# A change to a kernel

A Trainium2 kernel in raw Bass. Each change is traced through the code before it is run; then its result is given, and at the end why.

## The inputs

From the reference program:

~~~python
D_MODEL = 1024
BATCH = 1
SEQ = 512
DEPTH = 2
HEAD_DIM = 64
N_HEADS_A = 8
N_HEADS_B = 8
WIDTH_A = N_HEADS_A * HEAD_DIM
WIDTH_B = N_HEADS_B * HEAD_DIM
DILATED_CONFIGS = ((128, 1), (512, 4), (2048, 16))
SEG = 128
Q_BLOCK = 128
RET_HEADS = 4
RET_QK_DIM = D_MODEL // RET_HEADS
RET_V_DIM = 2 * D_MODEL // RET_HEADS
RET_CHUNK = 128
MLP_HIDDEN = 4 * D_MODEL
RMS_EPS = 1e-6
GN_EPS = 1e-6
EVEN_IN = 3 * WIDTH_A + 3 * WIDTH_B + N_HEADS_B
ODD_IN = 6 * D_MODEL
N_EVEN = (DEPTH + 1) // 2
N_ODD = DEPTH // 2
kernel_name = "hybrid_dilated_fox_retention_trunk"
_drawn_inputs = setup_inputs
def setup_inputs(seed: int = 0) -> dict:
    key = jax.random.key(seed)
    ks = jax.random.split(key, 12)
    f32 = jnp.float32
    out_scale = (2.0 * DEPTH) ** -0.5
    def dense(k, shape, fan_in, scale=1.0):
        return jax.random.normal(k, shape, f32) * (scale * fan_in ** -0.5)
    return {
        "x": jax.random.normal(ks[0], (BATCH, SEQ, D_MODEL), f32),
        "norm_mix_g": 1.0 + 0.02 * jax.random.normal(ks[1], (DEPTH, D_MODEL), f32),
        "norm_ffn_g": 1.0 + 0.02 * jax.random.normal(ks[2], (DEPTH, D_MODEL), f32),
        "even_w_in": dense(ks[3], (N_EVEN, D_MODEL, EVEN_IN), D_MODEL),
        "even_b_f": 2.0 + 0.5 * jax.random.normal(ks[4], (N_EVEN, N_HEADS_B), f32),
        "even_w_out": dense(ks[5], (N_EVEN, WIDTH_A + WIDTH_B, D_MODEL), WIDTH_A + WIDTH_B, out_scale),
        "odd_w_in": dense(ks[6], (N_ODD, D_MODEL, ODD_IN), D_MODEL),
        "odd_w_out": dense(ks[7], (N_ODD, 2 * D_MODEL, D_MODEL), 2 * D_MODEL, out_scale),
        "ffn_w_in": dense(ks[8], (DEPTH, D_MODEL, MLP_HIDDEN), D_MODEL),
        "ffn_w_out": dense(ks[9], (DEPTH, MLP_HIDDEN, D_MODEL), MLP_HIDDEN, out_scale),
        "final_g": 1.0 + 0.02 * jax.random.normal(ks[10], (D_MODEL,), f32),
    }
def setup_inputs(seed=0):
    import zlib
    import numpy as np
    out = dict(_drawn_inputs(seed))
    spreads = {}
    factors = {'norm_mix_g': 3.677, 'norm_ffn_g': 3.289, 'final_g': 2.927}
    for name, (base, spread) in spreads.items():
        noise = np.random.default_rng([zlib.crc32(name.encode()), seed]).standard_normal(out[name].shape)
        drawn = base * np.exp(spread * noise) if base else spread * noise
        out[name] = jnp.asarray(drawn.astype(out[name].dtype))
    for name, factor in factors.items():
        out[name] = (out[name] * factor).astype(out[name].dtype)
    return out
~~~

## The kernel

This version passes the check below. Parts that the changes do not touch are left out, as marked.

~~~python
from contextlib import ExitStack
import numpy as np
import concourse.bass as bass
from concourse import mybir
F32 = mybir.dt.float32
F32R = mybir.dt.float32r
BF16 = mybir.dt.bfloat16
F16 = mybir.dt.float16
ALU = mybir.AluOpType
ACT = mybir.ActivationFunctionType
P = 128
S = 512
D = 1024
TT = S // P
KT = D // P
HD = 64
WA = 512
NHEAD = 16
NFOX = 8
# ... lines 20 to 24 left out
NEG = -1e30
# ... lines 26 to 34 left out
PRODUCTS = ((0, True, (-1, 6), (-1, 2), (1, 0), False),
# ... lines 36 to 65 left out
TILES = {}
# ... lines 67 to 84 left out
        _loads[load_tile(_key)] += 2 if _section[0] == "qk" else 1
# ... lines 86 to 121 left out
    return TILES["qk", n][tile], slice(256 * cols, 256 * cols + 256)
# ... lines 123 to 134 left out
FIRST_X, FIRST_Z, FIRST_Y = 2, 0, 4
# ... lines 136 to 138 left out
E_PANELS = [("v", 0), ("qk", 0), ("qk", 1), ("qk", 2), ("v", 1), ("qk", 3), ("out", 0), ("out", 1)]
GATE_JOB = 4
# ... lines 141 to 143 left out
def e_first_job(n):
    return 4 * n + (1 if n >= 1 else 0)
def e_job_of(pair, which):
    panel = {0: 1, 1: 2, 2: 3, 3: 5}[pair // 2]
    return e_first_job(panel) + 2 * (pair % 2) + which
def e_lev(job):
    return e_aev(job) - (4 if job < e_first_job(4) else 8)
def e_aev(job):
    return job + 1 if job < GATE_JOB else job
STEPS = {7: [(0, None, None, None)],
         8: [(1, 0, None, None)],
         9: [(2, 1, 0, None)],
         10: [(3, 2, 1, None)],
         11: [(4, 3, 2, 0)],
# ... lines 158 to 174 stand in the diff
UNITS = ((3,), (2,), (1, 0))
ORDER = (3, 2, 1, 0)
OFF = {3: 0, 2: 512, 1: 896, 0: 1152}
# ... lines 178 to 183 stand in the diff
    return {27: 2, 28: 3}.get(j, j % 2)
def value_order(h):
    return (3, 2, 1, 0) if h % 2 else (0, 1, 2, 3)
def trunk(nc, x_in, norm_mix_g, norm_ffn_g, even_w_in, even_b_f, even_w_out, odd_w_in, odd_w_out,
# ... lines 188 to 196 left out
    with ExitStack() as ctx:
        def sb(name, shape, dt=F32):
            return ctx.enter_context(nc.sbuf_tensor(name, shape, dt))
        def sem(name):
            return ctx.enter_context(nc.semaphore(name))
# ... lines 202 to 206 left out
        h_at = nc.sbuf_base
        hT = [sb(f"hT_{part}", [P, KT, S], F32R) for part in ("hi", "lo")]
        arena_r_at = nc.sbuf_base
        arena_r = sb("arena_r", [P, 16, S], F32R)
        gain_at = nc.sbuf_base
        gain = sb("gain", [P, D])
        arena_at = nc.sbuf_base
        arena = sb("arena", [P, 10752])
        x_q = nc.alloc_sbuf_tensor_at("x_q", [P, TT * D], F32R, offset=x_at)
        arena_q = nc.alloc_sbuf_tensor_at("arena_q", [P, 10752], F32R, offset=arena_at)
# ... lines 217 to 226 stand in the diff
        ident = sb("ident", [P, P])
        causal = sb("causal", [P, P])
# ... lines 229 to 235 stand in the diff
        half_neg = sb("half_neg", [P, 1])
        gn_stats = sb("gn_stats", [P, 4, 6])
        gn_mv = sb("gn_mv", [P, 4, 2])
        gn_var = sb("gn_var", [P, 4])
        gn_rstd = sb("gn_rstd", [P, 4])
# ... lines 241 to 243 left out
        k_stack = arena_q[:, 2048:4096].rearrange("p (s h n) -> p s h n", s=2, h=2)
        k_lo = [part.rearrange("p (h n) -> p h n", h=2) for part in (x_q[:, 3 * D:4 * D], gain_q[:, :])]
        ROWS = (slice(0, HD), slice(HD, P))
        prob = arena[:, 4096:6656].rearrange("p (s n) -> p s n", s=2)
# ... lines 248 to 256 stand in the diff
        xn = arena[:, 4096:6144].rearrange("p (s n) -> p s n", s=2)
        junk = arena[:, 6656:7680]
        xn_start = h_f[:, 4096:6144].rearrange("p (s n) -> p s n", s=2)
        junk_start = arena[:, 8192:9216]
# ... lines 261 to 271 left out
        def a_blocks(stage):
            first, second = hf[:, 0:4], hf[:, 4:8]
# ... lines 274 to 293 left out
        def residual_part(i, t):
            rows, cols = PRODUCTS[i][4]
            return x[:, 2 * rows + t, 512 * cols:512 * cols + 512]
        def out_part_of(i, t):
            rows, cols = PRODUCTS[i][4]
# ... lines 299 to 315 left out
        QK_SUMS = {h: {"X": (2, 3), "Y": 0, "Z": 1} if h == 2 else {"X": (0, 1), "Y": 2, "Z": 3} for h in range(1, RH)}
# ... lines 317 to 325 left out
        rv_parts = [arena_q[:, o:o + 2048].rearrange("p (t n) -> p t n", t=TT) for o in (4096, 6144)]
        rv_f = arena[:, 6144:8192].rearrange("p (t n) -> p t n", t=TT)
        ATT_OFF = (0, 512, 896, 1152)
        QK_BANK = (2, 3, 0, 1)
        oT = [arena_r[:, 0:8, :], arena_r[:, 8:16, :]]
# ... lines 331 to 341 stand in the diff
        job_done = sem("job_done")
        aev = sem("aev")
        lev = sem("lev")
        last_key = sem("last_key")
        dev = sem("dev")
        x_landed = [sem(f"x_landed{t}") for t in range(TT)]
# ... lines 348 to 353 left out
        mask_made = sem("mask_made")
# ... lines 355 to 388 left out
        bias_landed = [sem(f"bias_landed{i}") for i in range(2)]
        score_done = sem("score_done")
        logit_ready = sem("logit_ready")
        prob_ready = sem("prob_ready")
# ... lines 393 to 398 stand in the diff
        o_summed = sem("o_summed")
        pv_done = sem("pv_done")
        rden_ready = sem("rden_ready")
        o_norm = sem("o_norm")
        oT_done = sem("oT_done")
        oT_hi = sem("oT_hi")
        oT_lo = sem("oT_lo")
# ... lines 406 to 408 left out
        t_made = {v: [sem(f"t_made_{v}_{half}") for half in range(2)] for v in (T1, T2, T3, T4)}
# ... lines 410 to 455 left out
        block = ctx.enter_context(nc.Block())
        @block.sync
        def _(sp):
            def load_x(t):
                sp.dma_start(x[:, t, :], x_tiles[t]).then_inc(x_landed[t], 16)
            def quarter(n, c, srcs):
# ... lines 462 to 465 left out
                for e, src in enumerate(srcs):
                    dst = raw[:, c, e, :]
                    if len(src.shape) == 3:
                        dst = dst.rearrange("p (w n) -> p w n", w=2)
# ... lines 470 to 486 left out
            first = e_panel(0)
# ... lines 488 to 494 left out
            with nc.allow_non_contiguous_dma(reason="eight biases, one a partition"):
                for dst, src in ((causal[:, :], c_causal), (delta, c_delta), (lncount, c_lncount),
                                 (bias_f[:, :], even_b_f.rearrange("a f -> f a"))):
                    sp.dma_start(dst, src).then_inc(const_landed, 16)
            sp.dma_start(wf[:, :, :], w_even[:, 6 * WA:6 * WA + NFOX].rearrange("(k p) n -> p k n", p=P)
                         ).then_inc(wf_landed, 16)
# ... lines 501 to 522 stand in the diff
            def split_done(key, half):
                sp.wait_ge(m_lo, split_count(*key, half))
            def added_by(section, values, half):
                for value in values:
                    sp.wait_ge(t_made[value][half], SUM_COUNT[section, value])
            def tile_free(key, half):
                kind, n, part = key
                if (kind, n) == ("mlp", 0):
                    tile = load_tile(key)
                    if tile < 2:
                        sp.wait_ge(lo_split, 4 * (PAN_O - 1) + 2 * tile + half + 1)
                    else:
                        sp.wait_ge(job_done, JOB_O - 4)
# ... lines 536 to 551 left out
            def block_in(key):
# ... lines 553 to 555 left out
                for half in range(2):
                    tile_free(key, half)
                    dst = raws[tile][:, 1024 * half:1024 * half + 1024].rearrange("p (k n) -> p k n", k=2)
# ... lines 559 to 590 left out
        def _(pe):
# ... lines 592 to 717 left out
            pe.transpose(bank[0][:, 0:KT], gain_rows, ident[0:KT, 0:KT]).then_inc(gain_turned, 1)
# ... lines 719 to 726 left out
            def scores_unit(h, u):
                q = 3 * h + u
                ready = ((4 * h - 1), 4 * h, 4 * h + 1)[u]
# ... lines 730 to 736 stand in the diff
                if h == 0 and u == 0:
                    pe.wait_ge(k_zeros, 4)
                for tb in UNITS[u]:
                    n = P * (tb + 1)
                    tokens = slice(P * tb, P * tb + P)
                    pe.matmul(dst[:, col:col + n], q_stack[:, st, head, tokens], k_stack[:, st, head, 0:n],
                              start=True, stop=False)
                    mm = pe.matmul(dst[:, col:col + n], q_stack[:, st, head, tokens], k_lo[st][:, head, 0:n],
# ... lines 745 to 747 left out
            def gather_values(h):
                if h:
# ... lines 750 to 761 stand in the diff
                            mm = pe.matmul(pv[:, 256 * tb + HD:256 * tb + 3 * HD], lo, v_parts[:, s, h % 8, HD:3 * HD],
                                           start=False, stop=(s == tb), skip_group_check=True)
                mm.then_inc(pv_done, 1)
            def turn_output(pair):
                pe.wait_ge(o_norm, pair + 1)
# ... lines 767 to 773 stand in the diff
                w, t = (n + 1) % 2, (j - e_first_job(6)) % 4
                for k in ks:
                    if t == 0 and k % 2 == 0:
                        pe.wait_ge(lo_split, 4 * n + k // 2 + 1)
                    if j == e_first_job(6):
                        pe.wait_ge(oT_lo, k + 1)
# ... lines 780 to 784 left out
            def e_job_free(j):
                if j < 2:
                    return
                p = {29: 25, 30: 26}.get(j, j - 2)
                if p == GATE_JOB:
                    pe.wait_ge(dev, 1)
# ... lines 791 to 797 stand in the diff
                b = c // 2
                for a, w in passes:
# ... lines 800 to 845 left out
            def k_tile(j, k):
                n = (j - 1) // 4
                q, w = j - e_first_job(n), (n + 1) % 2
                if n >= 6:
                    if k == 0 and j < 27:
                        e_job_free(j)
                    if k == 0 and j >= 27:
                        pe.wait_ge(logit_ready, 4 * NHEAD - (2 if j == 27 else 0))
# ... lines 854 to 857 left out
                if E_PANELS[n][0] == "v":
                    project(j, k, lambda k, a: hT[a][:, k, P * q:P * q + P], lambda k, b: panel_part(w, b, k))
                else:
# ... lines 861 to 872 stand in the diff
                    k_tile(j, k)
                    for n in range(i * pieces // len(jobs_k), (i + 1) * pieces // len(jobs_k)):
                        attention(*steps[n // 10], n % 10)
# ... lines 876 to 888 stand in the diff
                e_job_free(j)
                out_part(j, range(KT))
# ... lines 891 to 897 left out
            def qk_part(h, q, part, tokens, waits):
                use = USE["qk", h, part]
                first = QK_BANK[q]
                for k in range(4):
                    if waits:
                        w_ready(use, k)
                    for i, (a, b) in enumerate(PASSES):
                        stat = w_slots[use_slot(use)][:, a, k, P * q:P * q + P]
                        if tokens is None:
                            mov, dst = h_ops[:, part:part + 3:2, b, k, :], bank[first][:, :].rearrange("p (t n) -> p t n", t=2)
                        else:
                            mov, dst = h_ops[:, part + 2 * tokens, b, k, :], bank[first][:, 256 * tokens:256 * tokens + 256]
# ... lines 910 to 1098 left out
        def _(act):
            def split(n, c, slot, first_job=None):
                if first_job is not None:
                    act.wait_ge(job_done, first_job)
                act.wait_ge(raw_landed[c], 32 * n + 32)
                nc.scalar.activation(panel_quarter(slot, 0, c), raw[:, c], ACT.Copy).then_inc(hi_split, 1)
# ... lines 1105 to 1193 left out
                use, (tile, cols) = USE["qk", n, i // 2], qk_source(n, value)
# ... lines 1195 to 1203 left out
                        act.wait_ge(m_landed[2 * tile + half], LANDED["qk", n, QK_LOAD[value]])
# ... lines 1205 to 1371 left out
            nc.scalar.activation(wf_stack[:, :, 0:32].rearrange("p k (a n) -> p k a n", a=4),
                                 wf.rearrange("p k (a n) -> p k a n", a=1).to_broadcast([P, KT, 4, NFOX]),
                                 ACT.Copy).then_inc(wf_hi, 1)
            def exps(h, tbs):
                for tb in tbs:
                    c = ORDER.index(tb)
                    act.wait_ge(logit_ready, 4 * h + c + 1)
                    n = P * (tb + 1)
                    v = prob[:, h % 2, OFF[tb]:OFF[tb] + n]
                    pair, k = h // 2, 2 * tb + h % 2
                    nc.scalar.activation(v, v, ACT.Exp, bias=negmax[:, h % 2, c:c + 1], scale=-1.0,
# ... lines 1383 to 1418 stand in the diff
                        value_second(3 if n == 1 else j - 1)
                    if kind == "v":
                        act.wait_ge(job_done, j + 1)
                        if i == 0:
                            act.wait_ge(xn_ready, min(q + 1, 3))
                        if i == 1:
                            act.wait_ge(pv_done, 8)
                        nc.scalar.activation(v_parts[:, q, :, HD:2 * HD], bank[e_bank(j)][:, :].rearrange("p (h n) -> p h n", h=NFOX),
                                             ACT.Copy).then_inc(aev, 1)
                    if kind == "qk":
                        pair, which = 2 * i + q // 2, q % 2
                        act.wait_ge(job_done, j + 1)
                        if pair >= 2:
                            act.wait_ge(score_done, 6 * (pair - 1))
                        st, src = pair % 2, bank[j % 2]
                        for head, own in enumerate(ROWS):
                            if which == 0:
# ... lines 1436 to 1442 stand in the diff
                        last.then_inc(aev, 1)
# ... lines 1444 to 1450 stand in the diff
                                         ).then_inc(gate_low, 1)
                    act.wait_ge(gate_abs, 1)
                    nc.scalar.activation(gate[:, 2, :], gate[:, 1, :], ACT.Exp, scale=-1.0).then_inc(gate_exp, 1)
# ... lines 1454 to 1461 left out
            def qk_copy(h, n):
                sums, value = QK_SUMS[h], (B11, T1, T2)[n]
                if n == 1:
                    act.wait_ge(p_done, product_done(("qk", h, value)))
                    nc.scalar.activation(qf[:, 1, :, HIGH], bank[sums["Y"]][:, :].rearrange("p (k n) -> p k n", k=2),
                                         ACT.Copy).then_inc(qk_copied[1], 1)
                    return
                for m in range(2):
                    act.wait_ge(p_done, product_done(("qk", h, value), m))
                    nc.scalar.activation(qf[:, n // 2, m, LOW], bank[sums["X"][m]][:, 0:256], ACT.Copy,
                                         scale=-1.0 if n else 1.0).then_inc(qk_copied[n], 1)
            def qk_part_hi(h, part):
                act.wait_ge(qk_summed, 4 * (h - 1) + (1, 2, 4)[part])
                w, tokens = ((0, LOW), (1, LOW), (1, HIGH))[part]
                nc.scalar.activation(rq_parts[:, 0, w, :, tokens], qf[:, w, :, tokens], ACT.Copy).then_inc(qk_hi, 1)
# ... lines 1477 to 1492 left out
            def r_scale(h, t):
# ... lines 1494 to 1496 left out
                nc.scalar.activation(y_sb[:, t, :], y_sb[:, t, :], ACT.Copy,
                                     scale=gn_rstd[:, t:t + 1]).then_inc(y_ready, 1)
# ... lines 1499 to 1650 left out
        def _(dve):
            def split(n, c, slot):
                dve.wait_ge(hi_split, 4 * n + c + 1)
                nc.vector.tensor_tensor(panel_quarter(slot, 1, c), raw[:, c], panel_quarter(slot, 0, c).bitcast(F32),
                                        ALU.subtract).then_inc(lo_split, 1)
# ... lines 1656 to 1750 left out
            def first_normed(t, half):
# ... lines 1752 to 1756 left out
                done = xn_half if half == 0 else xn_ready
                nc.vector.scalar_tensor_tensor(out=xn[:, t % 2, c], in0=x[:, t, c], scalar=rstd[:, t:t + 1],
                                               in1=bank[2 + half][:, :], op0=ALU.mult, op1=ALU.mult).then_inc(done, 1)
# ... lines 1760 to 1781 left out
            hT_parts(0, 3)
            dve.wait_ge(const_landed, 16 * 4)
# ... lines 1784 to 1804 stand in the diff
                col = 0
# ... lines 1806 to 1884 stand in the diff
                for q in range(4):
                    j = e_first_job(n) + q
# ... lines 1887 to 1895 stand in the diff
                        split(n + 1, q, n % 2)
                    if kind == "v":
                        value_rest_of(j)
                    if kind == "qk":
                        pair, which = 2 * i + q // 2, q % 2
                        dve.wait_ge(aev, e_aev(j))
                        st, src = pair % 2, bank[j % 2]
                        for head, own in enumerate(ROWS):
                            if which == 0:
                                last = nc.vector.scalar_tensor_tensor(
                                    out=q_stack[ROWS[1 - head], st, head, :], in0=src[own, :], scalar=HD ** -0.5,
                                    in1=q_stack[own, st, head, :].bitcast(F32), op0=ALU.mult, op1=ALU.subtract)
                            else:
                                last = nc.vector.tensor_tensor(k_lo[st][own, head, :], src[own, :],
                                                               k_stack[own, st, head, :].bitcast(F32), ALU.subtract)
                        last.then_inc(lev, 1)
# ... lines 1912 to 2140 left out
                use, (tile, cols) = USE["qk", n, i // 2], qk_source(n, value)
# ... lines 2142 to 2461 left out
        def _(pool):
            nc.gpsimd.memset(arena[:, 10496:10752], 0.0).then_inc(zeros_made, 1)
            nc.gpsimd.memset(half_neg[:, :], -0.5).then_inc(half_made, 1)
            def load_gain(norm):
# ... lines 2466 to 2470 left out
                pool.dma_start(gain[:, :], gains[norm].to_broadcast([P, D])).then_inc(gain_landed, 16)
# ... lines 2472 to 2478 left out
            pool.wait_ge(xn_ready, 4)
            for n, (st, head) in enumerate(((0, 0), (0, 1), (1, 0), (1, 1))):
                nc.gpsimd.memset(k_lo[st][ROWS[1 - head], head, :].bitcast(F32), 0.0).then_inc(k_zeros, 1)
# ... lines 2482 to 2488 stand in the diff
                    pool.wait_ge(logit_ready, 4 * (h - 1))
                if h >= 8:
                    pool.dma_start(table[:, h % 2, :], negc_dram[h - 8:h - 7, :].to_broadcast([P, S])
                                   ).then_inc(bias_landed[h % 2], 16)
                    return
                nc.gpsimd.tensor_scalar(table[:, h % 2, :], delta, -(2.0 ** -(h + 1)), None,
                                        ALU.mult).then_inc(table_tmp, 1)
                pool.wait_ge(table_tmp, h + 1)
                nc.gpsimd.tensor_tensor(table[:, h % 2, :], table[:, h % 2, :], lncount,
                                        ALU.add).then_inc(table_ready, 1)
            def split_lo(n, c):
                pool.wait_ge(hi_split, 4 * n + c + 1)
# ... lines 2501 to 2506 stand in the diff
            bias_table(0)
            split_lo(2, 0)
            bias_table(1)
            pool.wait_ge(negc_ready, 1)
            pool.dma_start(negc_dram, negc).then_inc(negc_saved, 16)
            split_lo(2, 1)
# ... lines 2513 to 2547 stand in the diff
                part = slice(1024 * half, 1024 * half + 1024)
                pool.dma_start(raws[dst][:, part], raws[src][:, part], accum_op=ALU.add).then_inc(t_made[value][half], 16)
            def add_columns(n, value, half, dst, src):
                (to, to_cols), (of, of_cols) = qk_source(n, dst), qk_source(n, src)
                k = slice(2 * half, 2 * half + 2)
                to, of = (raws[tile].rearrange("p (k n) -> p k n", k=4)[:, k, cols] for tile, cols in ((to, to_cols), (of, of_cols)))
                pool.dma_start(to, of, accum_op=ALU.add).then_inc(t_made[value][half], 16)
# ... lines 2555 to 2577 left out
            def weight_sum(kind, n, value):
                first, third, second, fourth = TILES[kind, n]
# ... lines 2580 to 2595 left out
            def weight_sums(layer):
                norm, first = 2 * layer + 1, 2 * CHUNKS * layer
# ... lines 2598 to 2654 left out
    causal = np.where(np.arange(P)[None, :] > p, NEG, 0.0).astype(np.float32)
# ... lines 2656 to 2678 left out
~~~

## The check

Each version is built for the chip and then run in the instruction-level simulator with its race detector on. The run must end, and the outputs must be finite and agree with the reference within bounds. A version can fail by a data race, a semaphore race, a deadlock, NaN or inf, wrong values, a read of memory that it has not written, or a refusal by the build. The simulator fills memory that was never written with NaN and refuses most reads of bytes that still belong to an earlier tile.

## Change 1, to the kernel above

~~~diff
--- before.py
+++ after.py
@@ -158,17 +158,18 @@
          12: [(5, 4, 3, None)],
          13: [(6, 5, 4, 1)],
          14: [(7, 6, 5, None)],
-         15: [(None, 7, 6, 2)],
-         16: [(None, None, 7, None)],
-         17: [(None, None, None, 3)],
-         18: [(8, None, None, None)],
-         19: [(9, 8, None, None)],
-         21: [(10, 9, 8, None)],
-         22: [(11, 10, 9, None)],
-         23: [(12, 11, 10, 4)],
-         24: [(13, 12, 11, None), (14, 13, 12, 5), (15, 14, 13, None)]}
+         15: [(8, 7, 6, 2)],
+         16: [(9, 8, 7, None)],
+         17: [(10, 9, None, 3)],
+         18: [(11, 10, None, None)],
+         21: [(None, None, 8, None)],
+         22: [(12, 11, 9, None)],
+         23: [(13, 12, 10, 4)],
+         24: [(14, 13, 11, None), (15, 14, 12, 5)]}
 LAST_KEY = 24
-TAIL = [(None, 15, 14, 6), (None, None, 15, None), (None, None, None, 7)]
+TAIL = [(None, 15, 13, None), (None, None, 14, 6), (None, None, 15, None), (None, None, None, 7)]
+OWN = (13, 15)
+COPIED_PAIRS = 6
 EARLY_KT = 6
 WARM_UP = 9
 P_SCALE = 2.0 ** 14
@@ -178,6 +179,14 @@
 UNIT_BLOCKS = (4, 3, 3)
 UNIT_AT = (0, 8 * P, 14 * P)
 POOL_PANELS = range(2, 7)
+def same_parts_before(h):
+    if h == 0 or h == 8 or h in OWN:
+        return None
+    return h - 1 if h < 8 else h - 2
+def early_split(j):
+    return j - 1 in STEPS and STEPS[j - 1][0][0] is not None and j < LAST_KEY
+def landed_count(h):
+    return OWN.index(h) + 1 if h in OWN else h + 1 - sum(own < h for own in OWN)
 def value_count(j):
     return j if j < 4 else j - 13
 def out_bank(j):
@@ -217,10 +226,16 @@
         arena_f = nc.alloc_sbuf_tensor_at("arena_f", [P, KT * NFOX], F32, offset=arena_r_at)
         gain_q = nc.alloc_sbuf_tensor_at("gain_q", [P, D], F32R, offset=gain_at)
         v_parts = nc.alloc_sbuf_tensor_at("v_parts", [P, TT, NFOX, 3 * HD], BF16, offset=x_at)
-        v_rest = nc.alloc_sbuf_tensor_at("v_rest", [P, S], F32, offset=arena_r_at + 15 * S * 4)
-        p_parts = [nc.alloc_sbuf_tensor_at("p_parts_a", [P, 20 * P], F16, offset=arena_r_at + 12 * S * 4),
-                   nc.alloc_sbuf_tensor_at("p_parts_f", [P, 20 * P], F16, offset=arena_at + 8960 * 4)]
-        p_turned = nc.alloc_sbuf_tensor_at("p_turned", [P, 20 * P], F16, offset=arena_at + 6656 * 4)
+        v_rest = [nc.alloc_sbuf_tensor_at("v_rest_a", [P, S], F32, offset=arena_r_at + 12 * S * 4),
+                  nc.alloc_sbuf_tensor_at("v_rest_f", [P, S], F32, offset=arena_at + 10240 * 4)]
+        first_block = nc.alloc_sbuf_tensor_at("first_block", [P, P], F32, offset=arena_r_at + 6 * S * 4)
+        o_odd = nc.alloc_sbuf_tensor_at("o_odd", [P, S], F32, offset=arena_r_at + 7 * S * 4)
+        parts_r = nc.alloc_sbuf_tensor_at("parts_r", [P, 20 * P], F16, offset=arena_r_at + 13 * S * 4)
+        parts_f = nc.alloc_sbuf_tensor_at("parts_f", [P, 20 * P], F16, offset=arena_at + 8960 * 4)
+        parts_own = [nc.alloc_sbuf_tensor_at(f"parts_own{i}", [P, 20 * P], F16, offset=h_at + i * 5120) for i in range(2)]
+        turned_main = nc.alloc_sbuf_tensor_at("turned_main", [P, 20 * P], F16, offset=arena_at + 6656 * 4)
+        turned_own = [nc.alloc_sbuf_tensor_at(f"turned_own{i}", [P, 20 * P], F16, offset=h_at + (2 + i) * 5120)
+                      for i in range(2)]
         w_slots.append(nc.alloc_sbuf_tensor_at("w_raw", [P, 2, 4, 512], F32R, offset=raw_at + 4 * 4096))
         h_ops = nc.alloc_sbuf_tensor_at("h_ops", [P, 8, 2, 4, 256], F32R, offset=h_at)
         h_f = nc.alloc_sbuf_tensor_at("h_f", [P, 16384], F32, offset=h_at)
@@ -229,7 +244,7 @@
         bias_f = sb("bias_f", [NFOX, 1])
         negmax = sb("negmax", [P, 2, 4])
         den = sb("den", [P, 2, 8])
-        rden = sb("rden", [P, 8])
+        rden = sb("rden", [P, 2, 8])
         ssum = sb("ssum", [P, 5])
         var = sb("var", [P, 4])
         rstd = sb("rstd", [P, 4])
@@ -248,9 +263,9 @@
         table = arena[:, 7936:8960].rearrange("p (s n) -> p s n", s=2)
         delta = arena[:, 8960:9472]
         lncount = arena[:, 9472:9984]
-        o_sb = arena[:, 10240:10752]
+        o_sb = [arena[:, 10240:10752], o_odd[:, :]]
         gate = arena[0:NFOX, 4096:6144].rearrange("p (s n) -> p s n", s=4)
-        negc = o_sb[0:NFOX, :]
+        negc = o_sb[0][0:NFOX, :]
         zeros = arena[:, 10496:10752].bitcast(BF16)
         gain_rows = arena[0:KT, 6144:6272]
         gain_cols = arena[:, 6272:6280]
@@ -331,11 +346,19 @@
         bank = [ctx.enter_context(nc.psum_tensor(f"bank{i}", [P, 512], F32)) for i in range(5)]
         pv = ctx.enter_context(nc.psum_tensor("pv", [P, 1024], F32))
         bank += [pv[:, 0:512], pv[:, 512:1024], ctx.enter_context(nc.psum_tensor("bank7", [P, 512], F32))]
+        def parts_of(h):
+            if h in OWN:
+                return parts_own[OWN.index(h)]
+            return parts_f if h >= 8 and h % 2 == 0 else parts_r
+        def turned_of(h):
+            return turned_own[OWN.index(h)] if h in OWN else turned_main
+        def landed(h, u):
+            return (p_own if h in OWN else p_landed)[u], 16 * landed_count(h)
         def hi_of(h, u):
-            return p_parts[h // 8][:, UNIT_AT[u]:UNIT_AT[u] + P * UNIT_BLOCKS[u]]
+            return parts_of(h)[:, UNIT_AT[u]:UNIT_AT[u] + P * UNIT_BLOCKS[u]]
         def lo_of(h, u):
             o = UNIT_AT[u] + P * UNIT_BLOCKS[u]
-            return p_parts[h // 8][:, o:o + P * UNIT_BLOCKS[u]]
+            return parts_of(h)[:, o:o + P * UNIT_BLOCKS[u]]
         raw_landed = [sem(f"raw_landed{c}") for c in range(4)]
         hi_split = sem("hi_split")
         lo_split = sem("lo_split")
@@ -393,6 +416,8 @@
         p_hi = sem("p_hi")
         p_lo = sem("p_lo")
         p_landed = [sem(f"p_landed{u}") for u in range(3)]
+        p_own = [sem(f"p_own{u}") for u in range(3)]
+        key_copied = sem("key_copied")
         value_rest = sem("value_rest")
         value_mid = sem("value_mid")
         value_last = sem("value_last")
@@ -501,22 +526,32 @@
             def turn_parts(h):
                 for u in range(3):
                     sp.wait_ge(p_lo, 3 * h + u + 1)
-                    if h and u == 0:
-                        sp.wait_ge(pv_done, h)
+                    if u == 0 and h:
+                        sp.wait_ge(pv_done, {13: 12, 14: 13, 15: 14}.get(h, h))
                     o, n = UNIT_AT[u], 2 * UNIT_BLOCKS[u]
-                    sp.dma_start_transpose(p_turned[:, o:o + P * n].rearrange("p (k n) -> p k n", n=P),
-                                           p_parts[h // 8][:, o:o + P * n]).then_inc(p_landed[u], 16)
+                    sp.dma_start_transpose(turned_of(h)[:, o:o + P * n].rearrange("p (k n) -> p k n", n=P),
+                                           parts_of(h)[:, o:o + P * n]).then_inc(landed(h, u)[0], 16)
+            def copy_keys(pair):
+                sp.wait_ge(aev, e_aev(e_job_of(pair, 1)))
+                for head, own in enumerate(ROWS):
+                    sp.dma_start(k_stack[ROWS[1 - head], pair % 2, head, :].bitcast(F32),
+                                 k_stack[own, pair % 2, head, :].bitcast(F32)).then_inc(key_copied, 16)
+            def turn_next(steps):
+                for h, g, v, _ in steps:
+                    if (h, g) == (1, 0):
+                        turn_parts(0)
+                    if v is not None and v + 1 < NHEAD:
+                        turn_parts(v + 1)
             panel(1, e_panel(1))
             panel(2, e_panel(2))
             for n in range(1, 6):
                 for q in range(4):
+                    j = e_first_job(n) + q
                     quarter(n + 2, q, e_panel(n + 2)[2 * q:2 * q + 2])
-                    for _, g, _, _ in STEPS.get(e_first_job(n) + q, []):
-                        if g is not None:
-                            turn_parts(g)
-            for _, g, _, _ in TAIL:
-                if g is not None:
-                    turn_parts(g)
+                    if E_PANELS[n][0] == "qk" and q % 2 and 2 * E_PANELS[n][1] + q // 2 < COPIED_PAIRS:
+                        copy_keys(2 * E_PANELS[n][1] + q // 2)
+                    turn_next(STEPS.get(j, []))
+            turn_next(TAIL)
             sp.wait_ge(pv_done, NHEAD)
             for t in range(TT):
                 load_x(t)
@@ -730,7 +765,9 @@
                 if ready > 0:
                     pe.wait_ge(logit_ready, ready)
                 if u == 0:
-                    pe.wait_ge(lev, e_lev(e_job_of(h // 2, 1)))
+                    pe.wait_ge(lev, e_lev(e_job_of(h // 2, 1)) + (h == NHEAD - 1))
+                    if h // 2 < COPIED_PAIRS:
+                        pe.wait_ge(key_copied, 32 * (h // 2 + 1))
                 dst = bank[2 + q % 2]
                 col = 0
                 head, st = h % 2, (h // 2) % 2
@@ -750,12 +787,12 @@
                     pe.wait_ge(o_summed, h)
                 pe.wait_ge(value_last, 4 if h < 8 else 8)
                 for u in range(3):
-                    pe.wait_ge(p_landed[u], 16 * (h + 1))
+                    pe.wait_ge(*landed(h, u))
                     block = UNIT_AT[u]
                     for tb in UNITS[u]:
                         for s in range(tb + 1):
-                            hi = p_turned[:, block:block + P]
-                            lo = p_turned[:, block + P * UNIT_BLOCKS[u]:block + P * UNIT_BLOCKS[u] + P]
+                            hi = turned_of(h)[:, block:block + P]
+                            lo = turned_of(h)[:, block + P * UNIT_BLOCKS[u]:block + P * UNIT_BLOCKS[u] + P]
                             block += P
                             pe.matmul(pv[:, 256 * tb:256 * tb + 3 * HD], hi, v_parts[:, s, h % 8, :],
                                       start=(s == 0), stop=False, skip_group_check=True)
@@ -767,7 +804,7 @@
                 if pair:
                     pe.wait_ge(oT_lo, pair)
                 for t in range(TT):
-                    mm = pe.transpose(bank[7][:, P * t:P * t + P], o_sb[:, P * t:P * t + P], ident[:, :])
+                    mm = pe.transpose(bank[7][:, P * t:P * t + P], o_sb[pair % 2][:, P * t:P * t + P], ident[:, :])
                 mm.then_inc(oT_done, 1)
             def out_part(j, ks):
                 n = 6 + (j - e_first_job(6)) // 4
@@ -791,7 +828,7 @@
                 elif p < 4 or 17 <= p < 21:
                     pe.wait_ge(value_rest, value_count(p) + 1)
                 elif p < 25:
-                    pe.wait_ge(lev, e_lev(p))
+                    pe.wait_ge(lev, e_lev(p) + (p == LAST_KEY))
                 else:
                     pe.wait_ge(dev, 1 + p - 24)
             def value_part(q, c, passes=PASSES):
@@ -861,12 +898,12 @@
                     c = 256 * (q % 2) + P * (q // 2)
                     project(j, k, lambda k, a: panel_part(w, a, k)[:, c:c + P], lambda k, b: hT[b][:, k, :])
             def attention(h, g, v, pair, n):
-                if n == 0 and pair is not None:
-                    turn_output(pair)
+                if n == (0 if h == 14 else 1) and v is not None:
+                    gather_values(v)
                 if n in (0, 3, 6) and h is not None:
                     scores_unit(h, n // 3)
-                if n == 1 and v is not None:
-                    gather_values(v)
+                if n == 5 and pair is not None:
+                    turn_output(pair)
             def beside(steps, jobs_k):
                 pieces = 10 * len(steps)
                 for i, (j, k) in enumerate(jobs_k):
@@ -876,13 +913,12 @@
             for j in range(GATE_JOB + 1, 25):
                 beside(STEPS.get(j - 1, []), [(j, k) for k in range(KT)])
             last = STEPS[24]
-            beside(last[0:1], [(25, 0), (25, 1), (25, 2)])
-            beside(last[1:2], [(25, 3), (25, 4), (26, 0), (26, 1), (26, 2), (26, 3)])
-            beside(last[2:3], [(26, 4), (25, 5)])
-            beside(TAIL[0:1], [(26, 5), (27, 0), (27, 1), (27, 2), (27, 3), (27, 4)])
-            beside(TAIL[1:2], [(27, 5), (28, 0), (28, 1)])
-            beside(TAIL[2:3], [(28, 2), (28, 3)])
-            beside([], [(28, 4), (28, 5)])
+            beside(last[0:1], [(25, 0), (25, 1), (25, 2), (25, 3)])
+            beside(last[1:2], [(25, 4), (26, 0), (26, 1), (26, 2), (26, 3)])
+            beside(TAIL[0:1], [(26, 4), (25, 5), (26, 5), (27, 0), (27, 1), (27, 2)])
+            beside(TAIL[1:2], [(27, 3), (27, 4), (27, 5), (28, 0), (28, 1), (28, 2)])
+            beside(TAIL[2:3], [(28, 3), (28, 4)])
+            beside(TAIL[3:4], [(28, 5)])
             for j in range(25, 29):
                 out_part(j, range(EARLY_KT, KT))
             for j in range(29, 33):
@@ -1383,36 +1419,43 @@
                                          accum_out=den[:, pair % 2, k:k + 1]).then_inc(prob_ready, 1)
             def output_hi(pair):
                 act.wait_ge(oT_done, pair + 1)
-                nc.scalar.activation(oT[0][:, pair, :], bank[7][:, :], ACT.Copy).then_inc(oT_hi, 1)
+                nc.scalar.activation(oT[0][:, pair, :], bank[7][:, :], ACT.Copy, scale=P_SCALE ** -1).then_inc(oT_hi, 1)
             def parts_hi(g, u):
                 act.wait_ge(prob_ready, 4 * g + (1, 2, 4)[u])
-                if g:
-                    act.wait_ge(p_landed[u], 16 * g)
+                if same_parts_before(g) is not None:
+                    act.wait_ge(*landed(same_parts_before(g), u))
                 o, n = OFF[UNITS[u][0]], P * UNIT_BLOCKS[u]
                 nc.scalar.activation(hi_of(g, u), prob[:, g % 2, o:o + n], ACT.Copy, scale=P_SCALE).then_inc(p_hi, 1)
-            def step(h, g, v, pair):
+            def step(h, g, v, pair, next_split=None):
                 for u in range(3):
                     if g is not None:
                         parts_hi(g, u)
                 if h is not None:
                     exps(h, UNITS[0])
+                if next_split is not None:
+                    split_for(next_split)
+                if h is not None:
+                    exps(h, UNITS[1])
                 if pair is not None:
                     output_hi(pair)
-                for u in (1, 2):
-                    if h is not None:
-                        exps(h, UNITS[u])
+                if h is not None:
+                    exps(h, UNITS[2])
+            def split_for(j):
+                n = (j - 1) // 4 if j > GATE_JOB else 0
+                q = j - e_first_job(n)
+                split(n + 1, q, n % 2, e_first_job(n) if q == 0 else None)
             def value_second(j):
                 q = value_count(j) % 4
                 act.wait_ge(value_rest, value_count(j) + 1)
-                nc.scalar.activation(v_parts[:, q, :, 2 * HD:3 * HD], v_rest.rearrange("p (h n) -> p h n", h=NFOX),
+                nc.scalar.activation(v_parts[:, q, :, 2 * HD:3 * HD], v_rest[j // 17].rearrange("p (h n) -> p h n", h=NFOX),
                                      ACT.Copy).then_inc(value_mid, 1)
             for n, (kind, i) in enumerate(E_PANELS):
                 for q in range(4):
                     j = e_first_job(n) + q
-                    if j == LAST_KEY:
+                    if j == LAST_KEY or early_split(j):
                         pass
                     elif n < 7:
-                        split(n + 1, q, n % 2, e_first_job(n) if q == 0 else None)
+                        split_for(j)
                     elif q < 2:
                         w_hi(0, 0, q)
                     if kind == "v" and q or n in (1, 5) and q == 0:
@@ -1436,7 +1479,7 @@
                                 last = nc.scalar.activation(q_stack[own, st, head, :], src[own, :], ACT.Copy,
                                                             scale=HD ** -0.5)
                             else:
-                                for rows in ROWS:
+                                for rows in ROWS if pair >= COPIED_PAIRS else (own,):
                                     last = nc.scalar.activation(k_stack[rows, st, head, :], src[own, :], ACT.Copy)
                                 if j == LAST_KEY and head == 0:
                                     last.then_inc(last_key, 1)
@@ -1444,7 +1487,7 @@
                         if j == LAST_KEY:
                             split(n + 1, q, n % 2)
                     for st in STEPS.get(j, []):
-                        step(*st)
+                        step(*st, j + 1 if early_split(j + 1) else None)
                 if n == 0:
                     act.wait_ge(job_done, GATE_JOB + 1)
                     nc.scalar.activation(gate[:, 2, :], bank[GATE_JOB % 2][32:GATE_COLS, :], ACT.Copy
@@ -1784,21 +1827,12 @@
             dve.wait_ge(wf_hi, 1)
             nc.vector.tensor_tensor(wf_stack[:, :, 32:GATE_COLS], wf, wf_stack[:, :, 0:NFOX].bitcast(F32),
                                     ALU.subtract).then_inc(wf_lo, 1)
-            def mask(h, tb):
-                if tb == TT - 1:
-                    dve.wait_ge(bias_landed[h % 2], 16 * ((h - 8) // 2 + 1))
-                else:
-                    dve.wait_ge(logit_ready, 4 * h + TT - 1 - tb)
-                own = table[:, h % 2, P * tb:P * tb + P]
-                nc.vector.tensor_tensor(own, own, causal[:, :], ALU.add).then_inc(mask_made, 1)
             def logits(h, u):
                 if h == 0 and u == 0:
                     dve.wait_ge(negc_ready, 1)
                 if u == 0:
                     if h < 8:
                         dve.wait_ge(table_ready, h + 1)
-                if h >= 8 and u == 0:
-                    mask(h, TT - 1)
                 if h >= 2:
                     dve.wait_ge(p_lo, 3 * (h - 2) + u + 1)
                 dve.wait_ge(score_done, 3 * h + u + 1)
@@ -1806,79 +1840,74 @@
                 for tb in UNITS[u]:
                     n = P * (tb + 1)
                     c = ORDER.index(tb)
-                    tab = table[:, h % 2, S - n:S] if h < 8 else table[:, h % 2, 0:n]
-                    if h >= 8:
-                        dve.wait_ge(mask_made, 4 * (h - 8) + TT - tb)
+                    if h < 8:
+                        tab = table[:, h % 2, S - n:S]
+                    else:
+                        tab = table[:, h % 2, 0:n] if tb else first_block[:, :]
+                        dve.wait_ge(mask_made, 4 * (h - 8) + (4, 4, 3, 1)[tb])
                     nc.vector.tensor_tensor_reduce(
                         out=prob[:, h % 2, OFF[tb]:OFF[tb] + n], in0=bank[2 + (3 * h + u) % 2][:, col:col + n],
                         in1=tab, scale=-1.0, scalar=BIG, op0=ALU.add, op1=ALU.min,
                         accum_out=negmax[:, h % 2, c:c + 1]).then_inc(logit_ready, 1)
                     col += n
-                    if h >= 8 and tb:
-                        mask(h, tb - 1)
             def parts_lo(g, u):
                 dve.wait_ge(p_hi, 3 * g + u + 1)
                 o, n = OFF[UNITS[u][0]], P * UNIT_BLOCKS[u]
                 nc.vector.scalar_tensor_tensor(out=lo_of(g, u), in0=prob[:, g % 2, o:o + n], scalar=P_SCALE, in1=hi_of(g, u),
                                                op0=ALU.mult, op1=ALU.subtract).then_inc(p_lo, 1)
             def value_sum(h):
+                pair = h // 2
                 if h == 0:
                     dve.wait_ge(negc_saved, 16)
-                elif h % 2 == 0:
-                    dve.wait_ge(oT_done, h // 2)
+                elif pair >= 2 and h % 2 == 0:
+                    dve.wait_ge(oT_done, pair - 1)
                 dve.wait_ge(pv_done, h + 1)
-                out = o_sb.rearrange("p (t e n) -> p t e n", t=TT, e=2)[:, :, h % 2, :]
+                out = o_sb[pair % 2].rearrange("p (t e n) -> p t e n", t=TT, e=2)[:, :, h % 2, :]
                 parts = pv.rearrange("p (t a) -> p t a", t=TT)[:, :, 0:3 * HD].rearrange("p t (w n) -> p t n w", w=3)
                 nc.vector.tensor_reduce(out, parts, mybir.AxisListType.X, ALU.add).then_inc(o_summed, 1)
-            def normalise(pair):
-                dve.wait_ge(prob_ready, 8 * (pair + 1))
-                if pair:
-                    dve.wait_ge(o_norm, pair)
-                nc.vector.reciprocal(rden[:, :], den[:, pair % 2, :]).then_inc(rden_ready, 1)
-                dve.wait_ge(rden_ready, pair + 1)
-                dve.wait_ge(o_summed, 2 * (pair + 1))
-                heads = o_sb.rearrange("p (k n) -> p k n", k=8)
-                nc.vector.scalar_tensor_tensor(out=heads, in0=heads, scalar=P_SCALE ** -1,
-                                               in1=rden[:, :].rearrange("p (k o) -> p k o", o=1).to_broadcast([P, 8, HD]),
-                                               op0=ALU.mult, op1=ALU.mult).then_inc(o_norm, 1)
+                if h % 2 == 0:
+                    dve.wait_ge(prob_ready, 8 * (pair + 1))
+                    if pair >= 2:
+                        dve.wait_ge(o_norm, pair - 1)
+                    nc.vector.reciprocal(rden[:, pair % 2, :], den[:, pair % 2, :]).then_inc(rden_ready, 1)
+                elif h == NHEAD - 1:
+                    dve.wait_ge(rden_ready, pair + 1)
+                    dve.wait_ge(o_summed, h + 1)
+                    heads = o_sb[pair % 2].rearrange("p (k n) -> p k n", k=8)
+                    nc.vector.tensor_tensor(heads, heads, rden[:, pair % 2, :].rearrange("p (k o) -> p k o", o=1).to_broadcast([P, 8, HD]),
+                                            ALU.mult).then_inc(o_norm, 1)
             def output_lo(pair):
                 dve.wait_ge(oT_hi, pair + 1)
-                nc.vector.tensor_tensor(oT[1][:, pair, :], bank[7][:, :], oT[0][:, pair, :].bitcast(F32),
-                                        ALU.subtract).then_inc(oT_lo, 1)
+                nc.vector.scalar_tensor_tensor(out=oT[1][:, pair, :], in0=bank[7][:, :], scalar=P_SCALE ** -1,
+                                               in1=oT[0][:, pair, :].bitcast(F32), op0=ALU.mult,
+                                               op1=ALU.subtract).then_inc(oT_lo, 1)
             def key_lo(j, head):
                 st, src = (2 * E_PANELS[5][1] + (j - e_first_job(5)) // 2) % 2, bank[j % 2]
                 own = ROWS[head]
                 done = nc.vector.tensor_tensor(k_lo[st][own, head, :], src[own, :], k_stack[own, st, head, :].bitcast(F32),
                                                ALU.subtract)
-                if head == 1:
-                    done.then_inc(lev, 1)
+                done.then_inc(lev, 1)
             def step(h, g, v, pair):
-                if g is not None:
-                    parts_lo(g, 0)
                 if h is not None:
                     logits(h, 0)
                 if g is not None:
-                    parts_lo(g, 1)
-                    parts_lo(g, 2)
-                if h is not None:
-                    logits(h, 1)
-                if h == 13:
-                    dve.wait_ge(aev, e_aev(LAST_KEY))
-                    key_lo(LAST_KEY, 1)
-                if pair is not None:
-                    output_lo(pair)
+                    for u in range(3):
+                        parts_lo(g, u)
                 if v is not None:
                     value_sum(v)
                 if h is not None:
+                    logits(h, 1)
                     logits(h, 2)
-                if v is not None and v % 2 == 1:
-                    normalise(v // 2)
+                if pair is not None:
+                    output_lo(pair)
             def value_rest_of(j):
                 c = value_count(j)
                 dve.wait_ge(aev, e_aev(j))
-                if c:
+                if c == 4:
+                    dve.wait_ge(oT_done, 3)
+                elif c:
                     dve.wait_ge(value_last, c)
-                nc.vector.tensor_tensor(v_rest.rearrange("p (h n) -> p h n", h=NFOX),
+                nc.vector.tensor_tensor(v_rest[c // 4].rearrange("p (h n) -> p h n", h=NFOX),
                                         bank[e_bank(j)][:, :].rearrange("p (h n) -> p h n", h=NFOX),
                                         v_parts[:, c % 4, :, HD:2 * HD], ALU.subtract).then_inc(value_rest, 1)
             for n, (kind, i) in enumerate(E_PANELS):
@@ -1887,9 +1916,9 @@
                     if j == LAST_KEY:
                         dve.wait_ge(last_key, 1)
                         key_lo(j, 0)
-                        first, *others = STEPS[j]
-                        step(*first)
-                        for st in others:
+                        dve.wait_ge(aev, e_aev(j))
+                        key_lo(j, 1)
+                        for st in STEPS[j]:
                             step(*st)
                         continue
                     if kind != "out" and n + 1 not in POOL_PANELS:
@@ -2482,7 +2511,7 @@
                 pool.wait_ge(k_zeros, n + 1)
             def value_third(c):
                 pool.wait_ge(value_mid, c + 1)
-                nc.gpsimd.tensor_tensor(v_parts[:, c % 4, :, 0:HD], v_rest.rearrange("p (h n) -> p h n", h=NFOX),
+                nc.gpsimd.tensor_tensor(v_parts[:, c % 4, :, 0:HD], v_rest[c // 4].rearrange("p (h n) -> p h n", h=NFOX),
                                         v_parts[:, c % 4, :, 2 * HD:3 * HD], ALU.subtract).then_inc(value_last, 1)
             def bias_table(h):
                 if h >= 2:
@@ -2501,6 +2530,25 @@
                 pool.wait_ge(lo_split, 4 * n + c)
                 nc.gpsimd.tensor_tensor(panel_quarter((n + 1) % 2, 1, c), raw[:, c],
                                         panel_quarter((n + 1) % 2, 0, c).bitcast(F32), ALU.subtract).then_inc(lo_split, 1)
+            def mask(h, tb, dst=None):
+                own = table[:, h % 2, P * tb:P * tb + P]
+                nc.gpsimd.tensor_tensor(own if dst is None else dst, own, causal[:, :], ALU.add).then_inc(mask_made, 1)
+            def first_masks(h):
+                pool.wait_ge(bias_landed[h % 2], 16 * ((h - 8) // 2 + 1))
+                mask(h, TT - 1)
+                pool.wait_ge(logit_ready, 4 * h)
+                mask(h, 0, first_block[:, :])
+            def later_masks(h):
+                pool.wait_ge(logit_ready, 4 * h + 1)
+                mask(h, 2)
+                pool.wait_ge(logit_ready, 4 * h + 2)
+                mask(h, 1)
+            def normalise(pair):
+                pool.wait_ge(rden_ready, pair + 1)
+                pool.wait_ge(o_summed, 2 * (pair + 1))
+                heads = o_sb[pair % 2].rearrange("p (k n) -> p k n", k=8)
+                nc.gpsimd.tensor_tensor(heads, heads, rden[:, pair % 2, :].rearrange("p (k o) -> p k o", o=1).to_broadcast([P, 8, HD]),
+                                        ALU.mult).then_inc(o_norm, 1)
             for c in range(4):
                 value_third(c)
             pool.wait_ge(const_landed, 16 * 4)
@@ -2513,35 +2561,63 @@
             split_lo(2, 2)
             split_lo(2, 3)
             bias_table(2)
-            for c in range(4):
-                split_lo(3, c)
-                bias_table(3 + c)
+            split_lo(3, 0)
+            bias_table(3)
+            split_lo(3, 1)
+            bias_table(4)
+            split_lo(3, 2)
+            normalise(0)
+            bias_table(5)
+            split_lo(3, 3)
+            bias_table(6)
             split_lo(4, 0)
+            normalise(1)
             bias_table(7)
             split_lo(4, 1)
             pool.wait_ge(negc_saved, 16)
+            bias_table(8)
             split_lo(4, 2)
-            bias_table(8)
+            normalise(2)
+            first_masks(8)
+            bias_table(9)
+            later_masks(8)
             split_lo(4, 3)
-            bias_table(9)
+            first_masks(9)
+            bias_table(10)
+            later_masks(9)
             split_lo(5, 0)
+            normalise(3)
+            first_masks(10)
+            bias_table(11)
+            later_masks(10)
             split_lo(5, 1)
             value_third(4)
+            first_masks(11)
+            bias_table(12)
+            later_masks(11)
             split_lo(5, 2)
             value_third(5)
-            bias_table(10)
+            bias_table(13)
+            first_masks(12)
             split_lo(5, 3)
             value_third(6)
-            bias_table(11)
             split_lo(6, 0)
             value_third(7)
             split_lo(6, 1)
-            bias_table(12)
+            later_masks(12)
             split_lo(6, 2)
-            bias_table(13)
+            first_masks(13)
+            bias_table(14)
+            normalise(4)
+            later_masks(13)
+            first_masks(14)
+            bias_table(15)
             split_lo(6, 3)
-            bias_table(14)
-            bias_table(15)
+            later_masks(14)
+            normalise(5)
+            first_masks(15)
+            later_masks(15)
+            normalise(6)
             pool.wait_ge(score_done, 3 * NHEAD)
             load_gain(1)
             def add_tile(value, half, dst, src):
~~~

### Trace

1. Hunks in order.
- STEPS/TAIL: heads 8–11 move to jobs 15–18; OWN, COPIED_PAIRS.
- Helpers same_parts_before, early_split, landed_count.
- Buffers: v_rest a/f, first_block, o_odd, parts_r, parts_f, parts_own, turned_main, turned_own (over hT).
- rden doubled; o_sb per pair parity.
- parts_of, turned_of, landed; semaphores p_own, key_copied.
- SP: turn_next, copy_keys, pv_done map.
- PE: lev counts, key_copied, landed, order in attention, tail.
- ACT: scale in output_hi, parts_hi wait, early splits, single key copy.
- DVE: mask and normalise leave; value_sum, key_lo, step, value_rest_of.
- Pool: masks, normalise, new order.

2. Aliases. arena_r slots 0–7 are oT[0], 8–15 oT[1]. first_block is oT[0] pair 6, o_odd oT[0] pair 7, v_rest_a oT[1] pair 4, parts_r (5120 bytes from slot 13) oT[1] pairs 5–7. parts_f covers arena 8960:10240 (delta, lncount); v_rest_f is o_sb[0]. The own buffers take 20480 bytes of hT[0].

3. copy_keys. The access patterns are bitcast to F32 on both sides, so there is no cast on SP. The overwritten rows were last read by scores of pair−2; ACT waits `score_done >= 6*(pair-1)` before the aev that SP waits on. Could `key_copied >= 32*(pair+1)` be met by other increments? Pair 0 at job 6, pair 1 at job 8. SP issues pair 0's two DMAs after `aev >= 6`, pair 1's two after `aev >= 8`. PE waits for 32 in scores_unit(0,0), which runs beside job 8 at k=0 (STEPS[7], pieces 10 over 8 jobs_k: i=0 gives n=0). job_done for job 8 therefore follows that wait, aev 8 follows job_done 9, so pair 1's copies start after 32 was reached. Pair 1 (head 2, STEPS[9]) waits 64 beside job 10, pair 2's key job. Pair 2 (head 4, STEPS[11]) beside job 12, pair 3's key job. Pair 3 (head 6, STEPS[13]) beside job 14, pair 4's key job. Pair 4 (head 8, STEPS[15]) beside job 16, pair 5's key job. Each wait precedes the next pair's copies, so the counts are exact.

4. lev. key_lo now increments twice at job 24: e_lev(24)=16 means head 0, 17 head 1. Head 14 reads head 0, head 15 waits 17, e_job_free(26) waits 17. Consistent.

5. p_landed counts. landed_count: h≤12 gives h+1, 14 gives 14; own 1, 2. turn_parts(h) waits pv_done h, which follows the gather's wait on the prior count; 14 waits pv_done 13 (head 12, last user of turned_main); 15 waits pv_done 14 (head 13), ordering p_own. turned_own[0] over hT: written after p_lo 40, after job 24's DVE work, after job_done 25; hT reads end at job 24. parts_own[0] is written by ACT in TAIL[0], later still.

6. Parts reuse. Head 8 writes parts_f with no wait: delta and lncount were read by bias_table(7); logits(7) waited table_ready 8, and logit_ready chains to ACT. Head 9 waits head 7's landing, 10 waits 8, 12 waits 10, 14 waits 12. parts_r last serves head 11; output_lo(5) comes in STEPS[24][1], after gather 11. Closed.

7. Deadlock at job 21? ACT STEPS[17]: parts_hi(9) waits landed(7): SP turn_parts(7) at STEPS[15] (v=6) waits pv_done 7, gathered beside job 16. STEPS[18]: parts_hi(10) waits landed(8): turn_parts(8) at STEPS[16], needing p_lo 25 (DVE step 16) and pv_done 8 (beside 17). SP queue: quarters interleave, with waits left out. parts_lo(10) at step 18; turn_parts(9) at STEPS[21]. DVE logits(11) waits p_lo of head 9, step 17. Gather 8 beside job 22 needs value_last 8; pool value_third(7) precedes later_masks(12). But first_masks(12) waits `logit_ready >= 48` (step 18, met) and bias_table(13) `logit_ready >= 48`; both satisfiable. value_third(4) precedes first_masks(11): needs value_mid 5, ACT value_second(17) at job 18, before ACT's step 18; DVE value_rest_of(17) precedes step 17 and waits oT_done 3 (pair 2, beside job 16). No cycle.

8. v_rest_f against o_sb[0]. Write at c=4 waits oT_done 3 (pair 2 transposed). Next o_sb[0] write is value_sum(8): waits oT_done 3 and pv_done 9; gather 8 waited value_last 8, covering the last v_rest reads. v_rest_a: c=0..3, long before oT[1] pair 4.

9. first_block. Pool writes for head h after `logit_ready >= 4h`, which covers head h−1's last logits read. Head 8 is the first writer; DVE waits mask_made 4 for tb 0. output_hi(6) writes slot 6 in TAIL[1], after ACT's exps(15) waited logit_ready 64. Closed.

10. Mask counts. Order tb3, tb0, tb2, tb1 gives counts 1,2,3,4; waits (4,4,3,1). mask 2 writes block 2 after logit 4h+1 (tb3 read); mask 1 after 4h+2. mask_made increments come from one engine. first_masks(h) waits bias_landed; table overwrite by bias_table(h+2) waits logit_ready 4(h+1), after masks of h via mask_made. bias_table(9) before later_masks(8) needs logit_ready 32 only. bias_table(14) waits 52, after later_masks(12); 15 waits 56, after later_masks(13). first_masks(14) needs 56; normalise(4) needs o_summed 10 (step 22), fine. normalise(5) after later_masks(14): o_summed 12 comes at STEPS[24][0], and PE needs o_norm 6 at last[1] n=5, after scores 15 units 0,1; unit 1 waits logit_ready 60. Unit 2 (n=6) follows turn_output; normalise(5) precedes first_masks(15). No cycle.

11. den and rden. The reciprocal in value_sum(2p) waits prob_ready 8(p+1). When is den[pair%2] overwritten? By exps(2p+4). Pair 0: value_sum(0) is in step 9, after parts_lo(1); exps(4) waits logits(4), DVE step 11, later on the same queue. Pair 4: value_sum(8) at step 21, logits(12) at 22. Pair 5: value_sum(10) at step 23; logits(14) at 24[0]. The reciprocal increments rden_ready, the later logits increments logit_ready; DVE has waited on no rden_ready in between, but the order is read then later same-queue completion; pool's normalise chain exists only later. Pair 0: does DVE know of rden_ready before logits(4)? mask waits are absent; table_ready 5 comes from bias_table(4), before normalise(0). The Trainium skill's PSUM page calls the VectorE queue strict FIFO, and several DVE instructions lie between; the stale-read warning covers read-after-write. The old code waited `rden_ready` on DVE immediately, a wait now removed; whether the detector credits it is open.

12. o_sb. value_sum(even) waits oT_done pair−1, which covers normalise(pair−2). o_odd versus output_hi(7): written after oT_done 8, which follows the reads. Head 15's normalise on DVE waits rden_ready 8, o_summed 16; o_norm 7 comes from pool's normalise(6), 8 from DVE. Is DVE's increment ordered after pool's? DVE ran output_lo(6) in TAIL[1], after oT_done 7, after o_norm 7. Closed.

13. PSUM. pv gather waits o_summed h; bank 7 turn waits oT_lo. Jobs 27, 28 wait logit_ready 62 and 64, reachable after scores 15 finish in last[1]; later_masks(15) supplies them.

14. Weighing. No certain fault appears. The riskiest accesses are den after the removed rden_ready wait, ordered by the VectorE FIFO through logit_ready, and the hT aliases, closed through job_done 25. A pass is forecast.

Verdict before the run: it passes the check (chance of passing: 62 in 100).

### Result

The version passed the check. It also gave the right result on a Trainium2 chip.

## Why change 1 passed

A near version read memory that it had not written, or went out of bounds:

~~~text
RuntimeError: Attempt to read data for sbuf tensor arena (id: 15) accessed memory that's potentially conflicting with
  - arena_q_50 (line 225, 
~~~

From that version to this one:

~~~diff
--- before.py
+++ after.py
@@ -532,10 +532,9 @@
                     sp.dma_start_transpose(turned_of(h)[:, o:o + P * n].rearrange("p (k n) -> p k n", n=P),
                                            parts_of(h)[:, o:o + P * n]).then_inc(landed(h, u)[0], 16)
-            key_rows = arena[:, 2048:4096].rearrange("p (s h n) -> p s h n", s=2, h=2)
             def copy_keys(pair):
                 sp.wait_ge(aev, e_aev(e_job_of(pair, 1)))
                 for head, own in enumerate(ROWS):
-                    sp.dma_start(key_rows[ROWS[1 - head], pair % 2, head, :], key_rows[own, pair % 2, head, :]
-                                 ).then_inc(key_copied, 16)
+                    sp.dma_start(k_stack[ROWS[1 - head], pair % 2, head, :].bitcast(F32),
+                                 k_stack[own, pair % 2, head, :].bitcast(F32)).then_inc(key_copied, 16)
             def turn_next(steps):
                 for h, g, v, _ in steps:
~~~

The weak place was the new DMA in `copy_keys`, which reads key rows that ScalarE wrote. ScalarE writes them as `k_stack[rows, st, head, :]`, and `k_stack = arena_q[:, 2048:4096]` is a view of `arena_q`, an alias placed at `arena_at`. The passing version reads and writes through that same handle: `k_stack[own, pair % 2, head, :].bitcast(F32)`. The bitcast changes the dtype, not the tensor.

The near version built `key_rows = arena[:, 2048:4096]`: the same bytes under the name `arena`. The message reports a read of `arena` conflicting with `arena_q_50`. It names no instruction, but the only lines that differ are this DMA, and its source `key_rows[own, ...]` is the only read of `arena` among them. The deciding rule is the simulator's and shows in the message: a DMA's read, under one name, of SBUF bytes last written under another is refused.

The wait `sp.wait_ge(aev, e_aev(e_job_of(pair, 1)))` is the same in both versions, so ordering was not at fault. The near version on the chip: not run.

The bitcast matters as well. The Trainium skill, DMA: Bandwidth & Descriptors, states that a float32r destination always casts and that casting belongs to the GpSimd queue; this DMA is issued from SP.

The trace in hindsight. Step 3 came nearest: it settled the bitcast and the `key_copied` counts, but never asked under which name the key rows were written, the point the near version failed on.

Step 2 is false in "20480 bytes of hT[0]": `hT[0]` holds 8 × 512 × 4 = 16384 bytes a partition, so `turned_own[1]`, at bytes 15360 to 20480, runs 4096 bytes into `hT[1]`. Step 5 is false in "parts_own[0] is written by ACT in TAIL[0], later still": `parts_own[0]` serves head 13, whose `parts_hi` runs in STEPS[24][0], before `p_lo` reaches 40; TAIL[0] writes `parts_own[1]`, for head 15. Neither slip changes the verdict, since ScalarE waits `job_done` 25 at job 24 before those steps.

Step 7 rested on left-out waits in `quarter`. Step 11's open doubt, the removed `rden_ready` wait before `den` is rewritten, is settled for the detector: no race was reported.

To carry over. When a change adds a DMA or read over SBUF bytes that have several aliases from `alloc_sbuf_tensor_at`, check that it reads through the handle that last wrote them, using `bitcast` where only the dtype must differ.
